# A change to a kernel

A Trainium2 kernel in Tile. Each change is traced through the code before it is run; then its result is given, and at the end why.

## The inputs

From the reference program:

~~~python
D_MODEL = 1024
BATCH = 1
SEQ = 1024
DEPTH = 1
HEAD_DIM = 64
ATT_GROUPS = ((128, 1), (512, 4), (2048, 16))
HEADS_PER_GROUP = 4
N_ATT_HEADS = HEADS_PER_GROUP * len(ATT_GROUPS)
ATT_WIDTH = N_ATT_HEADS * HEAD_DIM
ATT_MERGED = HEADS_PER_GROUP * HEAD_DIM
BLK = 128
POOL_WINDOWS = (2, 4, 8, 16)
POOL_GROUP_WIDTH = 3 * D_MODEL // 16
POOL_WIDTH = POOL_GROUP_WIDTH * len(POOL_WINDOWS)
D_FF = 4 * D_MODEL
N_IN = 3 * ATT_WIDTH + POOL_WIDTH + 2 * D_MODEL
NORM_EPS = 1e-6
ALIBI_MAX_BIAS = 8.0
GRID_W = 64
N_ATT_HEADS_2 = 8
ATT_HEAD_DIM = 64
D_ATT = N_ATT_HEADS_2 * ATT_HEAD_DIM
WIN_H_MAX = 8
WIN_W = 16
Q_BLOCK_W = 16
KV_BLOCK_W = Q_BLOCK_W + WIN_W
N_COL_BLOCKS = GRID_W // Q_BLOCK_W
D_REC = D_MODEL
N_REC_BLOCKS = 16
REC_BLOCK = D_REC // N_REC_BLOCKS
CONV_W = 4
LRU_C = 8.0
N_DIR = 2
D_FF_2 = 4 * D_MODEL
EPS = 1e-6
D_IN = 3 * D_ATT + 2 * D_REC + 2 * D_MODEL
SPLITS = [int(v) for v in np.cumsum([D_ATT, D_ATT, D_ATT, D_REC, D_REC, D_MODEL])]
def setup_inputs(seed=0):
    out = dict(first_inputs(seed))
    for name, value in second_inputs(seed + 1).items():
        if name != "x":
            out[name + "_2"] = value
    return out
def setup_inputs(seed=0):
    import zlib
    import numpy as np
    out = dict(_drawn_inputs(seed))
    spreads = {}
    factors = {'norm_mix_g': 4.162, 'norm_mlp_g': 3.072, 'rpb_2': 64.0, 'b_rg_a_2': 8.0, 'b_rg_i_2': 8.0}
    for name, (base, spread) in spreads.items():
        noise = np.random.default_rng([zlib.crc32(name.encode()), seed]).standard_normal(out[name].shape)
        drawn = base * np.exp(spread * noise) if base else spread * noise
        out[name] = __import__('jax').numpy.asarray(drawn.astype(out[name].dtype))
    for name, factor in factors.items():
        out[name] = (out[name] * factor).astype(out[name].dtype)
    return out
~~~

## The kernel

This version passes the check below. Parts that the changes do not touch are left out, as marked.

~~~python
from collections import deque
from contextlib import ExitStack
import numpy as np
import concourse.bacc as bacc
import concourse.bass as bass
import concourse.tile as tile
from concourse import mybir
from concourse.bass_utils import run_bass_kernel_spmd
F32 = mybir.dt.float32
F32R = mybir.dt.float32r
AF = mybir.ActivationFunctionType
ALU = mybir.AluOpType
P = 128
T = 1024
D = 1024
NC = D // P
H = 512
NEG = -1.0e30
BIG = 3.0e38
EPS = 1e-6
DIL = (1, 4, 16)
N_HID = 32
# ... lines 23 to 32 stand in the diff
RB_VAR = (0, 1, 1, 2)
CST = {}
_o = 0
for _n, _w in (
    ("g_mix", 8), ("g_mlp", 8), ("g_fin", 8), ("g_ln1", 8), ("g_ln2", 8), ("g_lnf", 8),
    ("pscale", 6), ("b_in", 44), ("conv_b", 8), ("conv_w", 32), ("b_rg", 32), ("lam", 16),
    ("invw", 6), ("cnt", 96), ("ident", 128),
):
    CST[_n] = (_o, _w)
    _o += _w
NCST = _o
GRP_IN = {0: (0, 1), 1: (0, 1, 2), 2: (1, 2), 3: (3, 4), 4: (3, 4, 5), 5: (4, 5)}
class Unit:
    def __init__(self, name, k0, kc, c0, cw):
        self.name, self.k0, self.kc, self.c0, self.cw = name, k0, kc, c0, cw
        self.n = kc * cw
        self.off = None
        self.keep = False
        self.early = 2
        self.parts = [self]
        self.raw = self.hi = self.lo = None
    def data(self, mats):
        m = mats[self.name]
        b = m[self.k0 * P:(self.k0 + self.kc) * P, self.c0:self.c0 + self.cw]
        return b.reshape(self.kc, P, self.cw).transpose(1, 0, 2).reshape(P * self.n)
    def h(self, k, c=0, w=P):
        return self.hi[:, k * self.cw + c:k * self.cw + c + w]
    def l(self, k, c=0, w=P):
        return self.lo[:, k * self.cw + c:k * self.cw + c + w]
class Quad:
    def __init__(self, name, k0, m0, slots):
        self.u = [Unit(name, k0, NC, (m0 + e) * P, P) for e in range(2)]
        self.slots = slots
    def quarters(self):
        a, b = self.u[0].raw, self.u[1].raw
        return a[:, :H], a[:, H:], b[:, :H], b[:, H:]
class Oper:
    def __init__(self, quad, i, first):
        self.quad, self.i, self.first = quad, i, first
        self.parts = []
        self.early = 6
        if first:
            self.parts = quad.u if i == 1 else []
        elif i in (1, 2):
            self.parts = [quad.u[i - 1]]
            if i == 2:
                self.early = 1
        self.hi = self.lo = None
class Job:
    def __init__(self, units, fn, rate=0.0, ahead=None):
        self.units, self.fn, self.rate, self.ahead = units, fn, rate, ahead
class Prog:
    def __init__(self):
        self.jobs = []
        self.rate = 0.0
    def job(self, units, fn, ahead=None):
        self.jobs.append(Job(units, fn, self.rate, ahead))
def f32(ap):
    return ap.bitcast(F32)
def half(x, a):
    return x[a] if isinstance(x, list) else x[:, a * H:(a + 1) * H]
class Kern:
    def __init__(self, tc, ins, out, es):
        self.tc, self.nc, self.ins, self.out = tc, tc.nc, ins, out
        nc = self.nc
        self.pc = es.enter_context(tc.tile_pool(name="pc", bufs=1))
        self.pw = es.enter_context(tc.tile_pool(name="pw", bufs=3))
        self.pz = es.enter_context(tc.tile_pool(name="pz", bufs=36))
        self.pd = es.enter_context(tc.tile_pool(name="pd", bufs=1, space=bass.MemoryType.DRAM))
# ... lines 102 to 105 left out
        self.hook_wait = 0
# ... lines 107 to 111 left out
        self.cst = self.pc.tile([P, NCST], F32, tag="cst", name="cst")
        self.ones = self.pc.tile([P, P], F32R, tag="ones", name="ones")
        self.gg = self.pc.tile([P, 8], F32, tag="gg", name="gg")
        self.rcol = self.pc.tile([P, 24], F32, tag="rcol", name="rcol")
        self.cpos = self.pc.tile([P, 16], F32, tag="cpos", name="cpos")
        self.cneg = self.pc.tile([P, 16], F32, tag="cneg", name="cneg")
        self.oscr = [self.pd.tile([T, 264], F32, tag=f"oscr{g}", name=f"oscr{g}") for g in range(3)]
        self.v2 = [self.pd.tile([T, 256], F32, tag=f"v2{i}", name=f"v2{i}") for i in range(2)]
        self.x1 = [self.pd.tile([P, T], F32, tag=f"x1{i}", name=f"x1{i}") for i in range(NC)]
        self.sgr = [self.pd.tile([P, T], F32, tag=f"sgr{i}", name=f"sgr{i}") for i in range(NC)]
        self.res = [self.pd.tile([P, T], F32, tag=f"res{i}", name=f"res{i}") for i in range(NC)]
        self.hidd = [self.pd.tile([P, T], F32, tag=f"hid{i}", name=f"hid{i}") for i in range(N_HID)]
        self.nop = 0
        self.rec = [self.pd.tile([P, T], F32, tag=f"rec{i}", name=f"rec{i}") for i in range(NC)]
    def c(self, name, i=0, n=1):
        o, _ = CST[name]
        return self.cst[:, o + i:o + i + n]
    def ident(self, k=P):
        o, _ = CST["ident"]
        return self.cst[:k, o:o + k]
    def z(self, dt=F32, nm="z"):
        return self.pz.tile([P, T], dt, tag="z", name=nm)
    def u(self, nm):
        return self.z(F32R, nm)
    def mm(self):
        return self.pm.tile([P, T], F32, tag="mm", name="mm")
    @staticmethod
    def parts(ps):
        if isinstance(ps, list):
            return [(slice(a * H, (a + 1) * H), x) for a, x in enumerate(ps)]
        return [(slice(0, T), ps)]
    def bank(self):
        return self.pb.tile([P, H], F32, tag="bk", name="bk")
    def phase(self, name, nt4=5):
        self.nt4 = nt4
        if self.phs is not None:
            self.phs.close()
        self.phs = ExitStack()
        if name is None:
            self.phs = None
            return
        self.ph = self.phs.enter_context(self.tc.tile_pool(name=name, bufs=1))
    def t4(self, dt=F32, nm="t4"):
        return self.ph.tile([P, T], dt, tag="t4", name=nm, bufs=self.nt4)
    def tick(self):
        self.credit += self.rate
        while self.credit >= 1.0:
            self.credit -= 1.0
            self.advance()
    def advance(self):
        for lane in self.bg:
            while lane:
                try:
                    next(lane[0])
                    break
# ... lines 167 to 170 left out
            self.advance()
        self.credit = 0.0
    def load(self, un):
        w = self.ins["w"]
        slots = un.quad.slots if isinstance(un, Oper) else ("raw",)
        for x in un.parts:
            where = slots[un.quad.u.index(x)] if isinstance(un, Oper) else "raw"
            if where == "raw":
                x.raw = self.pw.tile([P, x.n], F32, tag="raw", name="raw")
            else:
                x.raw = self.z(nm="wraw") if where == "z" else self.t4(nm="wraw")
            self.nc.sync.dma_start(x.raw, w[x.off:x.off + P * x.n].rearrange("(p n) -> p n", p=P))
    def split(self, un):
        nc = self.nc
        if isinstance(un, Oper):
            self.split_oper(un)
            return
        if un.keep:
            un.hi, un.lo = self.z(F32R, "kwh"), self.z(F32R, "kwl")
        else:
            un.hi = self.pw.tile([P, un.n], F32R, tag="whi", name="whi")
            un.lo = self.pw.tile([P, un.n], F32R, tag="wlo", name="wlo")
        nc.scalar.activation(un.hi, un.raw, AF.Copy)
        nc.vector.tensor_tensor(un.lo, un.raw, f32(un.hi), ALU.subtract)
    def split_oper(self, un):
        G = self.nc.gpsimd
        if self.nop % 2 == 0:
            self.op_hi = self.pw.tile([P, T], F32R, tag="whi", name="whi")
            self.op_lo = self.pw.tile([P, T], F32R, tag="wlo", name="wlo")
        sl = slice((self.nop % 2) * H, (self.nop % 2) * H + H)
        self.nop += 1
        un.hi, un.lo = self.op_hi[:, sl], self.op_lo[:, sl]
        i = un.i
        a11, a12, a21, a22 = (un.quad.quarters() if i > 1 or un.first
                              else (un.quad.u[0].raw[:, :H], None, None, None))
        self.hilo({1: a11, 2: a12, 3: a12, 4: a22, 5: a21, 6: a11, 7: a11}[i], un.hi, un.lo)
        if i == (1 if un.first else 2):
            G.tensor_tensor(a21, a21, a22, ALU.add)
            G.tensor_tensor(a11, a21, a11, ALU.subtract)
        if i == 2:
            G.tensor_tensor(a12, a12, a11, ALU.subtract)
        if i == 6:
            G.tensor_tensor(a11, a22, a11, ALU.subtract)
    def run(self, jobs):
        units = [u for j in jobs for u in j.units]
        nl = [0]
        def loads(upto):
            while nl[0] < min(upto, len(units)):
                self.load(units[nl[0]])
                nl[0] += 1
        def early():
            while nl[0] < len(units) and nl[0] - ns[0] < units[nl[0]].early:
                loads(nl[0] + 1)
        start = [0]
        for j in jobs:
            start.append(start[-1] + len(j.units))
        ns = [0]
        def splits(upto):
            while ns[0] < min(upto, len(units)):
                loads(ns[0] + 1)
                self.split(units[ns[0]])
                ns[0] += 1
        self.start(loads, splits)
        loads(3)
        for i, j in enumerate(jobs):
            ahead = j.ahead or (2 if self.hooks else 1)
            splits(start[min(i + 1 + ahead, len(jobs))])
            early()
            self.rate = j.rate
            j.fn()
    def dense(self, terms, pair=False):
        nc = self.nc
        ps = self.mm() if not pair else [self.bank(), self.bank()]
        dst = ps if pair else [ps[:, :H], ps[:, H:]]
        n = len(terms)
        for i, (wh, wl, xh, xl) in enumerate(terms):
            for q, (w, x) in enumerate(((wh, xh), (wh, xl), (wl, xh))):
                for a in range(2):
                    nc.tensor.matmul(
                        dst[a], w, half(x, a),
                        start=(i == 0 and q == 0), stop=(i == n - 1 and q == 2),
                    )
            self.tick()
            if self.hooks:
                self.hook_wait -= 1
                if self.hook_wait <= 0:
# ... lines 257 to 262 left out
    def norm_after(self, fn, n=NC):
        self.hooks.append(fn)
        self.hook_wait = n
    def evac(self, fn):
        if self.hooks:
            self.late.append(fn)
        else:
            fn()
    def lin(self, un, c, xs, pair=False):
        return self.dense([(un.h(k, c), un.l(k, c), *xs[k]) for k in range(un.kc)], pair)
    def scaled(self, t, ps, scale=None):
        for sl, x in self.parts(ps):
            if scale is None:
                self.nc.vector.tensor_tensor(t[:, sl], x, self.rstd[:, sl], ALU.mult)
            else:
                self.nc.vector.scalar_tensor_tensor(t[:, sl], x, scale, self.rstd[:, sl], ALU.mult, ALU.mult)
    def hilo(self, src, hi, lo):
        self.nc.scalar.activation(hi, src, AF.Copy)
# ... lines 281 to 286 stand in the diff
        uh, ul = self.u("uh"), self.u("ul")
        nc.scalar.activation(uh, h, AF.Copy, scale=g)
        nc.vector.scalar_tensor_tensor(ul, h, g, f32(uh), ALU.mult, ALU.subtract)
        self.us[c] = (uh, ul)
    def norm_u2(self, c, h, g):
        nc = self.nc
# ... lines 293 to 302 stand in the diff
            nc.vector.scalar_tensor_tensor(lo[a], half(h, a), g, f32(hi[a]), ALU.mult, ALU.subtract)
        self.us[c] = (hi, lo)
    def norm_sq(self, h, g2=None, eng=None):
        nc = self.nc
        for s in range(len(self.ssq)):
            sq = self.t4(nm="sq")
            if s == 0:
                nc.scalar.activation(sq, h, AF.Square)
            else:
                nc.scalar.activation(sq, h, AF.Square, scale=g2)
            if self.ssq[s] is None:
                self.ssq[s] = sq
            else:
                (eng or nc.gpsimd).tensor_tensor(self.ssq[s], self.ssq[s], sq, ALU.add)
    def sum_split(self, s=0):
        hi, lo = self.t4(F32R, "ah"), self.t4(F32R, "al")
        self.hilo(self.ssq[s], hi, lo)
        self.ssq[s] = (hi, lo)
    def token_sum(self, s=0):
# ... lines 322 to 324 left out
        hi, lo = self.ssq[s]
        pss = []
# ... lines 327 to 332 left out
    def rsqrt(self, dst, w, n=H):
        nc = self.nc
        V = nc.vector
# ... lines 336 to 340 left out
    def norm_finish(self):
        self.rstd = self.pc.tile([P, T], F32, tag="rstd", name="rstd")
        for a, ps in enumerate(self.token_sum()):
# ... lines 344 to 348 left out
        V = nc.vector
        v1 = self.z(nm="v1")
        for a, ps in enumerate(self.token_sum(0)):
            V.tensor_scalar(v1[:, a * H:(a + 1) * H], ps, 1.0 / D, EPS, ALU.mult, ALU.add)
        self.rstd = self.pc.tile([P, T], F32, tag="rstd", name="rstd")
        for a, ps in enumerate(self.token_sum(1)):
# ... lines 355 to 362 left out
        for _ in range(7):
# ... lines 364 to 394 left out
    def qk_job(self, un, dst, d, scale, key):
        nc = self.nc
        def fn():
            ps = self.lin(un, 0, self.us, pair=(d == 1 and key[0] == "k"))
            self.evac(lambda: ev(ps))
        def ev(ps):
            t = self.z(nm="qk")
            dst[key] = t
            if d == 1:
                self.scaled(t, ps, scale)
                return
            r = min(d, 8)
            o = t.rearrange("p (r i) -> p i r", r=r)
            i0 = ps.rearrange("p (i r) -> p i r", r=r)
            i1 = self.rstd.rearrange("p (i r) -> p i r", r=r)
            if scale is None:
# ... lines 411 to 416 stand in the diff
        def fn():
            for q in range(2):
                ps = self.mm()
                for j in range(4):
                    o = ps[:, j * 256:(j + 1) * 256]
                    for k in range(NC):
                        un, kk = uns[k // 4], k % 4
                        uh, ul = self.us[k]
                        th, tl = self.tok(uh, d, 4 * q + j), self.tok(ul, d, 4 * q + j)
                        nc.tensor.matmul(o, th, un.h(kk, 0, 256), start=(k == 0), stop=False)
                        nc.tensor.matmul(o, th, un.l(kk, 0, 256), start=False, stop=False)
                        nc.tensor.matmul(o, tl, un.h(kk, 0, 256), start=False, stop=(k == NC - 1))
                        if k % 2 == 1:
                            self.tick()
                store(q, ps)
# ... lines 432 to 443 left out
    def attn1(self, g, src):
# ... lines 445 to 455 left out
        def scores(t):
# ... lines 457 to 459 left out
            pss = []
# ... lines 461 to 467 left out
        def softmax(t, pss):
# ... lines 469 to 474 left out
            for h in range(2):
                hh = 2 * hp + h
                b1 = (hh + 1) * 256
                nc.vector.tensor_tensor_reduce(
                    out=s[:, h * w:(h + 1) * w], in0=pss[h][:, :w], in1=bias[:, b1 - w:b1],
                    scale=-1.0, scalar=BIG, op0=ALU.add, op1=ALU.min, accum_out=o[:, hh, 64:65])
# ... lines 481 to 521 left out
        pss = scores(0)
# ... lines 523 to 537 left out
        V = nc.vector
        self.at = [(self.z(F32R, "ath"), self.z(F32R, "atl")) for _ in range(2)]
        cs = {}
# ... lines 541 to 581 left out
        G, V = nc.gpsimd, nc.vector
# ... lines 583 to 612 left out
    def grp_job(self, un, half):
        nc = self.nc
        def fn():
            pr = self.pooled
            n = 0
            for m in range(3 * half, 3 * half + 3):
# ... lines 619 to 624 left out
                hi, lo = al(F32R, "pmh"), al(F32R, "pml")
# ... lines 626 to 634 left out
    def ga_jobs(self, ug, ua, m):
# ... lines 636 to 639 left out
        def fb():
# ... lines 641 to 649 left out
            if m >= 2:
# ... lines 651 to 653 left out
                lo = self.z(F32R, "pll")
# ... lines 655 to 677 left out
    def conv_merged(self, c):
        hi, lo = self.u("mh"), self.u("ml")
        self.hilo(self.merged[c], hi, lo)
        self.merged[c] = None
        self.mx.append((hi, lo))
    def resid_job(self, un, m, src, gname):
        nc = self.nc
        def fn():
# ... lines 686 to 690 left out
            if src is self.x1:
                nc.vector.scalar_tensor_tensor(h, h, self.c("g_fin", m), ps, ALU.mult, ALU.add)
# ... lines 693 to 695 left out
            if m == 0:
                self.phase("phM")
                self.norm_start()
            if m < 5:
                self.norm_u2(m, h, self.c(gname, m))
            self.norm_sq(h, eng=nc.vector if m == NC - 1 else None)
            nc.sync.dma_start(self.res[m], h)
            if m == NC - 1:
                self.sum_split()
                for c in range(5, NC):
# ... lines 706 to 711 stand in the diff
            if i == 1:
                self.bg[0].append(self.build_t(gname))
            ps = self.lin(un, 0, self.us, pair=pair)
            self.evac(lambda: ev(ps))
        def ev(ps):
            t = self.t4(nm="relu")
            for sl, x in self.parts(ps):
                nc.vector.scalar_tensor_tensor(t[:, sl], x, 0.0, self.rstd[:, sl], ALU.max, ALU.mult)
            nc.scalar.activation(t, t, AF.Square)
            nc.sync.dma_start(self.hidd[i], t)
        return fn
    def build_t(self, gname):
        nc = self.nc
        V, G = nc.vector, nc.gpsimd
# ... lines 726 to 760 left out
    def seven(self, un, b):
        nc = self.nc
        n = NC // 2
        ps = self.bank()
        for k in range(n):
            xh, xl = b(k)
            for q, (w, x) in enumerate(((un.hi, xh), (un.hi, xl), (un.lo, xh))):
                nc.tensor.matmul(
                    ps, w[:, k * P:(k + 1) * P], x, start=(k == 0 and q == 0), stop=(k == n - 1 and q == 2))
            self.tick()
        return ps
    def in_step(self, un, st, t, extra=None):
        nc = self.nc
        V, G, S = nc.vector, nc.gpsimd, nc.scalar
# ... lines 775 to 778 left out
        def fn():
# ... lines 780 to 784 left out
            s1, u2, u3, w = st["t0"][:, :H], st["t0"][:, H:], st["t1"][:, :H], st["t1"][:, H:]
            r0, r1 = self.rstd[:, :H], self.rstd[:, H:]
            c11, c12, c21, c22 = (half(st[h], a) for h in ("h0", "h1") for a in range(2))
# ... lines 788 to 824 left out
        self.hraw[b, k, e] = x
    def out_prep(self, b, i, k):
        G = self.nc.gpsimd
        if k % 2 == 0:
            self.ob[b, i, k // 2] = (self.u("obh"), self.u("obl"))
        sl = slice((k % 2) * H, (k % 2) * H + H)
        hi, lo = (x[:, sl] for x in self.ob[b, i, k // 2])
        b11, b12 = (half(self.hraw[b, k, 0], a) for a in range(2))
        if i > 1:
            b21, b22 = (half(self.hraw[b, k, 1], a) for a in range(2))
        self.hilo(b11 if i in (1, 7) else b12 if i == 5 else b21 if i in (2, 4) else b22, hi, lo)
        if i == 1:
            G.tensor_tensor(b12, b12, b11, ALU.subtract)
        elif i == 3:
            G.tensor_tensor(b22, b22, b12, ALU.subtract)
        elif i == 6:
            G.tensor_tensor(b11, b22, b11, ALU.subtract)
            G.tensor_tensor(b21, b21, b22, ALU.subtract)
    def out_step(self, un, b, p):
# ... lines 844 to 846 left out
        def operand(k):
            sl = slice((k % 2) * H, (k % 2) * H + H)
            return tuple(x[:, sl] for x in self.ob[b, i, k // 2])
        def fn():
# ... lines 851 to 868 left out
            sl = slice((p % 2) * H, (p % 2) * H + H)
            if b == 0:
                if p % 2 == 0:
                    self.xs[i, p // 2] = self.z(nm="xs")
                nc.scalar.activation(self.xs[i, p // 2][:, sl], ps, AF.Copy)
            else:
# ... lines 875 to 880 stand in the diff
        self.hidr[i] = x
    def hid_split(self, i):
        hi, lo = self.u("hh"), self.u("hl")
        self.hilo(self.hidr.pop(i), hi, lo)
        self.hidq[i] = (hi, lo)
    def hid_next(self, i0):
        for _ in range(12):
# ... lines 888 to 890 left out
        for _ in range(6):
# ... lines 892 to 896 left out
    def add_seven(self):
        V, G = self.nc.vector, self.nc.gpsimd
# ... lines 899 to 914 left out
    def ff_out_job(self, un, m2, blk, last, cb):
        nc = self.nc
        def fn():
            if m2 == 0:
                if blk == N_BLK * 2:
                    self.load_res(range(4, NC))
                    self.bg[0].append(self.add_seven())
                    self.bg[1].append(self.hid_next(HB * (blk + 1)))
                else:
                    self.drain()
                self.hid = [self.hidq.pop(HB * blk + k) for k in range(HB)]
            for e in range(2):
                m = 2 * m2 + e
                ps = self.lin(un, e * P, self.hid)
                nc.vector.tensor_tensor(self.h[m], ps, self.h[m], ALU.add)
                if last:
                    cb(m)
        return fn
    def ff(self, pr, w1, w2, gname, cb):
        pr.rate = 1.0
# ... lines 935 to 947 left out
        pairs = [(Quad(w1, 0, N_IN0 + 2 * n, ("raw", "z")), {}) for n in range(nq)]
        tail = {2: [(self.out_load, (0, k, 0)) for k in range(4)],
                5: [(self.out_prep, (0, 1, 0))],
                7: [(self.out_load, (0, k, 1)) for k in range(4)] + [(self.out_prep, (0, 1, 1))],
                4: [(self.out_prep, (0, 1, 2))], 3: [(self.out_prep, (0, 1, 3))]}
        for n, i in order:
            quad, st = pairs[n]
# ... lines 955 to 963 stand in the diff
                    steps.append((un, self.out_step(un, b, p)))
        for n, (un, fn) in enumerate(steps):
            left = len(steps) - n
            pr.job([un], fn, 4 if left >= 4 else (3, 2, 2)[3 - left])
        nb = N_HID // HB
        for blk in range(2 * N_BLK, nb):
            last = blk == nb - 1
            if last and cb is None:
                uns = [Unit(w2, blk * HB, HB, m2 * 2 * P, 2 * P) for m2 in range(NC // 2)]
                for un in uns:
                    un.keep = True
                for span in ((0, 512), (512, 768), (768, 1024)):
                    for m2, un in enumerate(uns):
# ... lines 977 to 981 left out
    def ff_end_job(self, un, m2, blk, span):
        nc = self.nc
        V, G, S = nc.vector, nc.gpsimd, nc.scalar
        n = span[1] - span[0]
        sl = slice(*span)
        def fn():
# ... lines 988 to 990 left out
            for e in range(2):
# ... lines 992 to 994 left out
                for k in range(HB):
                    xh, xl = self.hid[k]
# ... lines 997 to 1013 left out
    def sum_sq(self, m, n):
        V, G = self.nc.vector, self.nc.gpsimd
# ... lines 1016 to 1023 left out
    def finish(self, acc, sq, span):
# ... lines 1025 to 1029 left out
        ps = self.bank()
# ... lines 1031 to 1039 left out
        for c in range(NC):
            if c % 2 == 0:
                yield
                res = self.z(nm="res").rearrange("p (c t) -> p c t", c=2)[:, :, :n]
            h = self.h[c][:, span[0]:span[1]]
            eng = nc.gpsimd if c % 4 == 3 else nc.vector
# ... lines 1046 to 1055 left out
        def fn():
            ps = self.lin(un, 0, self.us, pair=(bi in (4, 5)))
            self.evac(lambda: ev(ps))
        def ev(ps):
            t = self.z(nm="qk2")
            self.scaled(t, ps)
            if scale is None:
                nc.vector.tensor_scalar(t, t, self.c("b_in", bi), None, ALU.add)
            else:
                tq = self.z(nm="q2")
                for g in range(2):
                    sl = slice(g * H, (g + 1) * H)
                    nc.vector.tensor_scalar(
                        tq[:, sl].rearrange("p (n r c) -> p r n c", n=4, r=8),
                        t[:, sl].rearrange("p (r n c) -> p r n c", r=8, n=4),
                        self.c("b_in", bi), scale, ALU.add, ALU.mult)
                t = tq
            dst[key] = t
# ... lines 1074 to 1101 left out
        ns = len(steps)
# ... lines 1103 to 1169 left out
        ps = scores(0)
# ... lines 1171 to 1188 left out
        V = nc.vector
# ... lines 1190 to 1195 left out
        nc.scalar.activation(e, e, AF.Exp, scale=-1.0)
# ... lines 1197 to 1224 left out
    def lru_front(self, c, zt, y):
        nc = self.nc
        V, G, S = nc.vector, nc.gpsimd, nc.scalar
        raw = self.ph.tile([P, 512], F32, tag="rgr", name="rgr", bufs=1)
# ... lines 1229 to 1243 left out
        uh, ul = self.z(F32R, "uch"), self.z(F32R, "ucl")
# ... lines 1245 to 1252 left out
        for _ in range(4):
# ... lines 1254 to 1277 left out
    def lru_back(self, c, gy, aa, ii):
        nc = self.nc
        V, G, S = nc.vector, nc.gpsimd, nc.scalar
# ... lines 1281 to 1309 left out
    def grec_job(self, un, m):
        nc = self.nc
        def fn():
            t = self.z(nm="sgr")
            self.scaled(t, self.lin(un, 0, self.us))
            nc.sync.dma_start(self.sgr[m], t)
        return fn
    def gatt_jobs(self, ug, ua, m):
        nc = self.nc
        def fa():
            if m == 0:
                at, self.att2 = self.att2, []
                for x in at:
                    pr2 = self.u("ah2"), self.u("al2")
                    self.hilo(x, *pr2)
                    self.att2.append(pr2)
            t = self.merged[m] = self.z(nm="mixed")
            self.scaled(t, self.lin(ug, 0, self.us))
            self.sig(t, self.c("b_in", 28 + m))
# ... lines 1329 to 1363 stand in the diff
        self.uc = [None] * NC
        self.att2 = []
        self.fin = []
        qkv = [dict() for _ in range(3)]
# ... lines 1368 to 1379 stand in the diff
                if g == 0:
                    self.rcols(range(3))
                    self.phase("phA")
                vf()
                self.bg[0].append(self.attn1(g, qkv[g]))
                if g == 2:
                    self.bg[0].append(self.combine1())
            pr.job(uns, vfn)
        pr.rate = 0.9
        for c in range(6):
            un = Unit("w_in", 0, NC, 2304 + P * c, P)
            pr.job([un], self.pool_job(un, c))
# ... lines 1392 to 1400 left out
        for half in range(2):
# ... lines 1402 to 1407 left out
        xs = [self.ins["x"][m * P:(m + 1) * P, :] for m in range(NC)]
# ... lines 1409 to 1425 left out
        for hh in range(2):
# ... lines 1427 to 1433 left out
            uns = [Unit("w_in_2", 4 * i, 4, 1024 + 256 * hh, 256) for i in range(2)]
# ... lines 1435 to 1445 left out
        pr.rate = 1.5
        for m in range(NC):
            un = Unit("w_in_2", 0, NC, 4608 + P * m, P)
            if m == 6:
                pr.rate = 1.0
                for c in range(NC):
                    uu = Unit("w_in_2", 0, NC, 1536 + P * c, P)
                    uy = Unit("w_in_2", 0, NC, 2560 + P * c, P)
                    if c == 0:
                        pr.job([], self.lru_phase)
                    self.uy_jobs(pr, uu, uy, c)
            pr.job([un], self.grec_job(un, m))
        pr.rate = 1.0
        later = []
        for m in range(NC):
            un = Unit("w_in_2", 0, NC, 3584 + P * m, P)
            ja, jb = self.gatt_jobs(un, Unit("w_att_o", 0, 4, P * m, P), m)
            pr.job([ja[0]], ja[1])
            later.append(jb)
# ... lines 1465 to 1500 stand in the diff
def _alibi():
    slopes = (np.float32(2.0) ** (np.float32(-8.0) * (np.arange(12, dtype=np.float32) + np.float32(1.0))
                                  / np.float32(12))).astype(np.float32)
    i = np.arange(P)[:, None]
    j = np.arange(2 * P)[None, :]
    steps = P + i - j
    out = np.full((3, P, 4, 2 * P), NEG, np.float32)
    for g, d in enumerate(DIL):
# ... lines 1509 to 1579 left out
def kernel(**inputs):
# ... lines 1581 to 1591 left out
    ins = {n: nc.dram_tensor("in_" + n, v.shape, F32, kind="ExternalInput").ap() for n, v in arrays.items()}
    out = nc.dram_tensor("out", (D, T), F32, kind="ExternalOutput").ap()
    mats = _mats(a)
    with tile.TileContext(nc) as tc, ExitStack() as es:
        with tc.manual_schedule():
            k = Kern(tc, ins, out, es)
            jobs = k.program()
# ... lines 1599 to 1605 stand in the diff
                        packed.append(x.data(mats))
            arrays["w"] = np.concatenate(packed)
            ins["w"] = nc.dram_tensor("in_w", (off,), F32, kind="ExternalInput").ap()
            k.run(jobs)
            k.phase(None)
    r = run_bass_kernel_spmd(nc, [{"in_" + n: v for n, v in arrays.items()}], core_ids=[0])
    return np.ascontiguousarray(r.results[0]["out"].T)[None]
~~~

## The check

Each version is built for the chip and then run in the instruction-level simulator with its race detector on. The run must end, and the outputs must be finite and agree with the reference within bounds. A version can fail by a data race, a semaphore race, a deadlock, NaN or inf, wrong values, a read of memory that it has not written, or a refusal by the build. The simulator fills memory that was never written with NaN and refuses most reads of bytes that still belong to an earlier tile. Tile gives a tile its slot at its first write; tiles of one tag take their slots in the order in which the code first writes them, while other ready work may be reordered; a deadlock over slots is found when the kernel is built.

## Change 1, to the kernel above

~~~diff
--- before.py
+++ after.py
@@ -23,10 +23,14 @@
 HB = 4
 N_IN0 = 4
 N_LEAD = 2
-H0, H1, H2 = 16, 8, 8
+H0, H1, H2 = 21, 8, 8
+N_WARM = 8
+PIECES = (slice(0, 2 * P), slice(2 * P, 4 * P), slice(4 * P, 8 * P))
 N_BLK = 3
 SEVEN_IN = (1, 2, 6, 5, 7, 4, 3)
 SEVEN_OUT = (1, 2, 3, 5, 6, 7, 4)
+SLOTS = (("raw", "raw"), ("raw", "t4"), ("t4", "t4"), ("t4", "t4"))
+SLOTS_Z = (("raw", "raw"), ("raw", "z"), ("z", "z"), ("z", "z"))
 WINDOWS = (2, 4, 8, 16)
 COL0 = (0, 8, 24, 40)
 COLN = (24, 32, 32, 24)
@@ -281,6 +285,7 @@
         self.nc.vector.tensor_tensor(lo, src, f32(hi), ALU.subtract)
     def norm_start(self, nsum=1):
         self.us = [None] * NC
+        self.u2 = {}
         self.ssq = [None] * nsum
     def norm_u(self, c, h, g):
         nc = self.nc
@@ -293,10 +298,11 @@
         if c >= NC // 2:
             self.norm_u(c, h, g)
             return
-        if c % 2 == 0:
-            self.u2 = [self.u("u2") for _ in range(4)]
+        if c // 2 not in self.u2:
+            self.u2[c // 2] = [self.u("u2") for _ in range(4)]
+        u2 = self.u2[c // 2]
         sl = slice((c % 2) * H, (c % 2) * H + H)
-        hi, lo = [x[:, sl] for x in self.u2[:2]], [x[:, sl] for x in self.u2[2:]]
+        hi, lo = [x[:, sl] for x in u2[:2]], [x[:, sl] for x in u2[2:]]
         for a in range(2):
             nc.scalar.activation(hi[a], half(h, a), AF.Copy, scale=g)
         for a in range(2):
@@ -411,6 +417,25 @@
                 nc.vector.tensor_tensor(o, i0, i1, ALU.mult)
             else:
                 nc.vector.scalar_tensor_tensor(o, i0, scale, i1, ALU.mult, ALU.mult)
+        return fn
+    def first_job(self, dst):
+        nc = self.nc
+        def fn():
+            pss = [self.mm() for _ in range(2)]
+            for k in range(NC):
+                xh, xl = self.us[k]
+                for un, ps in zip(self.first, pss):
+                    for q, (w, x) in enumerate(((un.h(k), xh), (un.h(k), xl), (un.l(k), xh))):
+                        for a in range(2):
+                            nc.tensor.matmul(
+                                half(ps, a), w, half(x, a),
+                                start=(k == 0 and q == 0), stop=(k == NC - 1 and q == 2))
+                    self.tick()
+                    self.hook_wait -= 1
+            for c, ps in enumerate(pss):
+                t = self.z(nm="qk")
+                dst["q", c] = t
+                self.evac(lambda t=t, ps=ps: self.scaled(t, ps, 0.125))
         return fn
     def v_job(self, uns, store, d, g):
         nc = self.nc
@@ -706,6 +731,59 @@
                     self.norm_u2(c, self.h[c], self.c(gname, c))
                 self.norm_after(self.norm_finish, H1)
         return fn
+    def h_load(self, m, src):
+        self.h[m] = self.z(nm="h")
+        self.nc.sync.dma_start(self.h[m], src[m])
+    def resid_ev(self, src, gname):
+        nc = self.nc
+        V, G, S = nc.vector, nc.gpsimd, nc.scalar
+        def first(m, a, y):
+            x = half(self.h[m], a)
+            if src is self.x1:
+                V.scalar_tensor_tensor(x, x, self.c("g_fin", m), y, ALU.mult, ALU.add)
+            else:
+                V.tensor_tensor(x, x, y, ALU.add)
+        def norm(m):
+            if m == 0:
+                self.norm_start()
+            h = self.h[m]
+            self.norm_u2(m, h, self.c(gname, m))
+            self.norm_sq(h, eng=V if m == NC - 1 else None)
+            nc.sync.dma_start(self.res[m], h)
+            if m == NC - 1:
+                self.sum_split()
+                self.norm_after(self.norm_finish, H1)
+        def ev(i, p, ps):
+            u = self.half_u(i, p)
+            m0, m1 = 2 * p, 2 * p + 1
+            if i == 1:
+                if p == 0:
+                    self.phase("phM")
+                S.activation(u, ps, AF.Copy)
+                first(m0, 0, ps)
+                return
+            c11, c12 = half(self.h[m0], 0), half(self.h[m0], 1)
+            if i == 2:
+                V.tensor_tensor(c11, ps, c11, ALU.add)
+                self.h_load(m1, src)
+                return
+            c21, c22 = half(self.h[m1], 0), half(self.h[m1], 1)
+            if i == 3:
+                first(m0, 1, ps)
+            elif i == 5:
+                V.tensor_tensor(c12, ps, c12, ALU.add)
+                first(m1, 1, ps)
+            elif i == 6:
+                V.tensor_tensor(u, ps, u, ALU.add)
+                G.tensor_tensor(c12, c12, u, ALU.add)
+            elif i == 7:
+                V.tensor_tensor(u, ps, u, ALU.add)
+                G.tensor_tensor(c22, c22, u, ALU.add)
+                self.todo.append(lambda: (first(m1, 0, u), norm(m0)))
+            else:
+                V.tensor_tensor(c21, ps, c21, ALU.add)
+                norm(m1)
+        return ev
     def ff_in_job(self, un, i, pair, gname):
         nc = self.nc
         def fn():
@@ -875,6 +953,35 @@
                 x = self.xs[i, p // 2][:, sl]
                 nc.vector.tensor_tensor(x, ps, x, ALU.add)
         return fn
+    def block(self, pr, w, b, slots, ev, after):
+        quads = [Quad(w, 0, 2 * p, slots[p]) for p in range(4)]
+        n = 28
+        for i in SEVEN_OUT:
+            for p in range(4):
+                un = Oper(quads[p], i, False)
+                pr.job([un], self.block_step(un, b, p, ev, after), 4 if n >= 4 else (3, 2, 2)[3 - n])
+                n -= 1
+    def block_step(self, un, b, p, ev, after):
+        i = un.i
+        j = SEVEN_OUT.index(i)
+        def operand(k):
+            sl = slice((k % 2) * H, (k % 2) * H + H)
+            return tuple(x[:, sl] for x in self.ob[b, i, k // 2])
+        def fn():
+            ps = self.seven(un, operand)
+            todo, self.todo = self.todo, []
+            for x in todo:
+                x()
+            if j < 6:
+                self.out_prep(b, SEVEN_OUT[j + 1], p)
+            elif after:
+                after(p)
+            ev(i, p, ps)
+        return fn
+    def half_u(self, i, p):
+        if i == 1 and p % 2 == 0:
+            self.uu[p // 2] = self.z(nm="uu")
+        return self.uu[p // 2][:, (p % 2) * H:(p % 2) * H + H]
     def hid_load(self, i):
         x = self.z(nm="hraw")
         self.nc.sync.dma_start(x, self.hidd[i])
@@ -955,9 +1062,8 @@
             extra = before_out(tail[i]) if n == nq - 1 and i in tail else None
             un = Oper(quad, i, True)
             steps.append((un, self.in_step(un, st, N_IN0 + 2 * n, extra)))
-        slots = (("raw", "raw"), ("raw", "t4"), ("t4", "t4"), ("t4", "t4"))
         for b in range(N_BLK):
-            quads = [Quad(w2, NC * b, 2 * p, slots[p]) for p in range(4)]
+            quads = [Quad(w2, NC * b, 2 * p, SLOTS[p]) for p in range(4)]
             for i in SEVEN_OUT:
                 for p in range(4):
                     un = Oper(quads[p], i, False)
@@ -1329,35 +1435,68 @@
         def fb():
             if m == 0:
                 self.drain()
-                self.rx, self.mx = [], []
+                self.phase("phR")
             t = self.merged[m]
-            rt = self.t4(nm="rl")
+            rt = self.z(nm="hraw")
             nc.sync.dma_start(rt, self.rec[m])
+            self.hraw["rec", m % 4, m // 4] = rt
             ps = self.lin(ua, 0, self.att2)
             nc.vector.tensor_tensor(t, ps, t, ALU.mult)
-            hi, lo = self.u("rh"), self.u("rl")
-            self.hilo(rt, hi, lo)
-            self.rx.append((hi, lo))
+            if m >= 4:
+                self.out_prep("rec", 1, m - 4)
         return (ug, fa), (ua, fb)
-    def rec_job(self, un, m):
-        nc = self.nc
-        def fn():
-            t = self.t4(nm="sg")
+    def rec_ev(self, i, p, ps):
+        nc = self.nc
+        V, G, S = nc.vector, nc.gpsimd, nc.scalar
+        u = self.half_u(i, p)
+        c = self.rc
+        def gate(m):
+            self.sgt[m] = t = self.z(nm="sg")
             nc.sync.dma_start(t, self.sgr[m])
             self.sig(t, self.c("b_in", 36 + m))
-            ps = self.lin(un, 0, self.rx)
-            nc.vector.tensor_tensor(t, ps, t, ALU.mult)
-            nc.vector.tensor_tensor(self.merged[m], self.merged[m], t, ALU.add)
-            hi, lo = self.u("xh"), self.u("xl")
-            self.hilo(self.merged[m], hi, lo)
-            self.merged[m] = None
-            self.mx.append((hi, lo))
-        return fn
+        def done(m, a):
+            x, t = half(c[m], a), half(self.sgt[m], a)
+            V.tensor_tensor(x, x, t, ALU.mult)
+            G.tensor_tensor(half(self.merged[m], a), half(self.merged[m], a), x, ALU.add)
+        if i == 1:
+            S.activation(u, ps, AF.Copy)
+            return
+        if i == 2:
+            c[2 * p] = self.z(nm="rc")
+        if i == 5:
+            c[2 * p + 1] = self.z(nm="rc")
+        c0, c1 = c[2 * p], c.get(2 * p + 1)
+        if i == 2:
+            V.tensor_tensor(half(c0, 0), ps, u, ALU.add)
+        elif i == 3:
+            S.activation(half(c0, 1), ps, AF.Copy)
+        elif i == 5:
+            V.tensor_tensor(half(c0, 1), ps, half(c0, 1), ALU.add)
+            S.activation(half(c1, 1), ps, AF.Copy)
+            self.todo.append(lambda: gate(2 * p))
+        elif i == 6:
+            V.tensor_tensor(u, ps, u, ALU.add)
+            G.tensor_tensor(half(c0, 1), half(c0, 1), u, ALU.add)
+            self.todo.append(lambda: (done(2 * p, 0), done(2 * p, 1)))
+        elif i == 7:
+            V.tensor_tensor(u, ps, u, ALU.add)
+            G.tensor_tensor(half(c1, 1), half(c1, 1), u, ALU.add)
+            self.todo.append(lambda: (gate(2 * p + 1), done(2 * p + 1, 1)))
+        else:
+            V.tensor_tensor(half(c1, 0), ps, u, ALU.add)
+            done(2 * p + 1, 0)
+    def rec_after(self, p):
+        if p == 0:
+            for m in range(NC):
+                self.hraw["o2", m % 4, m // 4] = self.merged[m]
+        self.out_prep("o2", 1, p)
+        self.h_load(2 * p, self.x1)
     def program(self):
         pr = Prog()
         self.h = [None] * NC
         self.hid = [None] * HB
         self.hidr, self.hidq, self.hraw, self.ob, self.xs, self.todo = {}, {}, {}, {}, {}, []
+        self.rc, self.sgt, self.uu = {}, {}, {}
         self.pooled = [None] * 6
         self.pms = [None] * 6
         self.merged = [None] * NC
@@ -1368,12 +1507,16 @@
         pr.rate = 0.0
         for g in range(3):
             pr.rate = (1.0, 0.85, 0.85)[g]
-            for c in range(2):
-                un = Unit("w_in", 0, NC, 256 * g + P * c, P)
-                pr.job([un], self.qk_job(un, qkv[g], DIL[g], 0.125, ("q", c)))
+            uns = [Unit("w_in", 0, NC, 256 * g + P * c, P) for c in range(2)]
+            if g == 0:
+                self.first = uns
+                pr.job([], self.first_job(qkv[g]), 1)
+            else:
+                for c, un in enumerate(uns):
+                    pr.job([un], self.qk_job(un, qkv[g], DIL[g], 0.125, ("q", c)))
             for c in range(2):
                 un = Unit("w_in", 0, NC, 768 + 256 * g + P * c, P)
-                pr.job([un], self.qk_job(un, qkv[g], DIL[g], None, ("k", c)))
+                pr.job([un], self.qk_job(un, qkv[g], DIL[g], None, ("k", c)), 1 if (g, c) == (0, 0) else None)
             uns = [Unit("w_in", 4 * i, 4, 1536 + 256 * g, 256) for i in range(2)]
             vf = self.v_job(uns, self.v_store1(qkv[g], g), DIL[g], g)
             def vfn(vf=vf, g=g):
@@ -1465,36 +1608,62 @@
         for u, f in later:
             pr.job([u], f)
         pr.rate = 0.0
-        for m in range(NC):
-            un = Unit("w_rec_o", 0, NC, P * m, P)
-            pr.job([un], self.rec_job(un, m))
-        for m in range(NC):
-            un = Unit("w_out_2", 0, NC, P * m, P)
-            pr.job([un], self.resid_job(un, m, self.x1, "g_ln2"))
+        self.block(pr, "w_rec_o", "rec", SLOTS, self.rec_ev, self.rec_after)
+        self.block(pr, "w_out_2", "o2", SLOTS_Z, self.resid_ev(self.x1, "g_ln2"), None)
         self.ff(pr, "w_ff1", "w_ff2", "g_ln2", None)
         return pr.jobs
     def start(self, loads, splits):
         nc = self.nc
-        loads(1)
-        nc.sync.dma_start(self.cst, self.ins["cst"])
         nc.vector.memset(f32(self.ones), 1.0)
+        warm = self.bank()
+        for _ in range(N_WARM):
+            nc.tensor.matmul(warm[:, :P], f32(self.ones), f32(self.ones), start=True, stop=True)
         self.phase("ph0")
         self.norm_start()
-        xs = []
-        for c in range(NC):
-            x = self.z(nm="x")
-            nc.sync.dma_start(x, self.ins["x"][c * P:(c + 1) * P, :])
-            xs.append(x)
-            if c == 3:
-                loads(2)
-        splits(1)
-        for c in range(NC):
+        g = CST["g_mix"][1]
+        uns = self.first
+        for un in uns:
+            un.raw = self.pw.tile([P, un.n], F32, tag="raw", name="raw")
+            un.hi = self.pw.tile([P, un.n], F32R, tag="whi", name="whi")
+            un.lo = self.pw.tile([P, un.n], F32R, tag="wlo", name="wlo")
+        xs = [self.z(nm="x") for _ in range(NC)]
+        w = self.ins["w"]
+        def x_in(c, sl=slice(0, T)):
+            nc.sync.dma_start(xs[c][:, sl], self.ins["x"][c * P:(c + 1) * P, sl])
+        def w_in(un, p):
+            src = w[un.off:un.off + P * un.n].rearrange("(p n) -> p n", p=P)
+            nc.sync.dma_start(un.raw[:, PIECES[p]], src[:, PIECES[p]])
+        def w_split(un, p):
+            sl = PIECES[p]
+            self.hilo(un.raw[:, sl], un.hi[:, sl], un.lo[:, sl])
+        nc.sync.dma_start(self.cst[:, :g], self.ins["cst"][:, :g])
+        w_in(uns[0], 0)
+        x_in(0, slice(0, H))
+        x_in(0, slice(H, T))
+        w_in(uns[1], 0)
+        x_in(1)
+        for p, cs in ((1, (2, 3)), (2, (4, 5, 6, 7))):
+            for un in uns:
+                w_in(un, p)
+            for c in cs:
+                x_in(c)
+        nc.sync.dma_start(self.cst[:, g:], self.ins["cst"][:, g:])
+        w_split(uns[0], 0)
+        uh, ul = self.u("uh"), self.u("ul")
+        self.us[0] = (uh, ul)
+        gm = self.c("g_mix", 0)
+        for a in range(2):
+            nc.scalar.activation(half(uh, a), half(xs[0], a), AF.Copy, scale=gm)
+            nc.vector.scalar_tensor_tensor(half(ul, a), half(xs[0], a), gm, f32(half(uh, a)), ALU.mult, ALU.subtract)
+        w_split(uns[1], 0)
+        for c in range(1, NC):
+            if c in (2, 4):
+                for un in uns:
+                    w_split(un, c // 2)
             self.norm_u(c, xs[c], self.c("g_mix", c))
-            if c == 5:
-                splits(2)
         def squares():
             for c in range(NC):
-                self.norm_sq(xs[c], eng=nc.vector if c % 2 else nc.gpsimd)
+                self.norm_sq(xs[c], eng=nc.vector)
                 yield
         self.bg[0].append(squares())
         self.norm_after(self.norm_finish, H0)
@@ -1599,7 +1768,7 @@
             off = 0
             packed = []
             for j in jobs:
-                for u in j.units:
+                for u in (k.first if j is jobs[0] else j.units):
                     for x in u.parts:
                         x.off = off
                         off += P * x.n
~~~

### Trace

1. The diff, in order.
 - Constants: `H0` 16 to 21, `N_WARM`, `PIECES`, `SLOTS`, `SLOTS_Z`.
 - `norm_start`/`norm_u2`: `self.u2` becomes a dict keyed by `c // 2` (tag z).
 - `first_job`: two `mm` PSUM tiles, both q columns interleaved over k.
 - `h_load`, `resid_ev`: residual and norm on a seven-product block.
 - `block`, `block_step`, `half_u`: Oper jobs, `ob`, `uu` tiles.
 - `ff`: `slots` becomes `SLOTS`.
 - `fb`, `rec_ev`, `rec_after`: phase `phR`, `rt` in z, `rc`, `sgt`.
 - `program`: the first job has no units; two blocks replace 16 jobs.
 - `start`: warm matmuls, piecewise loads and splits. Packing uses `k.first` for job 0.

2. Start. `g = CST["g_mix"][1]` is 8 and g_mix has offset 0, so `cst[:, :8]` holds every scale that `norm_u` reads. The rest is loaded later in the same function. PIECES cover columns 0:256, 256:512 and 512:1024, so k 0-1, 2-3, 4-7. `w_split(un, c // 2)` at c = 2 and 4 gives pieces 1 and 2, and piece 0 is split separately. All 1024 columns of raw, hi and lo are written for both units. The warm matmuls read `ones` after its memset and write 128 columns of one bank, fp32, each with start=True; nobody reads them.

3. Weight offsets. Are the first units packed? `k.first if j is jobs[0] else j.units`: job 0 is `first_job`, the first `pr.job` call printed, so both units get `off` and data before `run`. They are not in `run`'s unit list, so `loads(3)` loads k0, k1 and v0. Raw has 3 slots: f0, f1, k0, then k1 takes f0's slot and v0 takes f1's. Both were released by splits already issued.

4. whi/wlo, 3 slots. Job 0 has ahead 1: `splits(start[2])` = 1 unit, so f0, f1, k0. Job 1 has ahead 1 and splits k1, which waits for the matmuls of `first_job`, earlier on PE. Job 2, hooks empty by then, splits v0 and v1: k1, v0, v1. It fits.

5. Hook. `first_job` subtracts 16 from 21, leaving 5, and never fires. The k0 dense fires at its fifth term. Its `pair` takes two `bk` banks, the two `mm` tiles take four banks, and `token_sum` takes more. Does that fit? The pool bufs and the body of `token_sum` are left out (lines 102-105, 322-332). Two mm tiles leave four banks, enough for the pair and two sums if pb holds four. No printed line contradicts this. The eight `squares` steps have run by tick 8 at rate 1.0. The late evacuations read `self.rstd` when called, with `t` and `ps` bound as defaults.

6. Accumulation groups in `first_job`: each half of an mm tile is 2 KiB, one bank, with one start (k=0, q=0) and one stop. The Trainium skill's PSUM page says a first matmul clears the bits of its own bank only; four groups lie in four banks, so the interleaving is harmless.

7. Algebra of the seven products. Weights: S1=a21+a22, S2=S1-a11, S4=a12-S2, S3=a22-S2. Operands: T1=b12-b11, T2=b22-T1, T3=T2-b11, and b21-T2. In `rec_ev`: c11=P2+P1; c12=P3+P5+(P1+P6); c22=P5+(P1+P6+P7); c21=P4+(P1+P6+P7), where P4 uses the negated T4. These are Winograd's sums. `resid_ev` adds the same terms onto x once per quarter: 11 at i=1, 12 at i=3, 22 at i=5, 21 in the todo of i=7. All match.

8. Could the o2 block read `merged` too early? In `fn`, `after(p)` precedes `ev`. At (4,0) it reads merged[0], finished by the todos of i=6. At (4,1) it reads merged[1], whose half 1 came from the todo of i=7 and half 0 from `ev(4,0)`. At (4,3) it reads merged[3], finished by `ev(4,1)`. merged[4..7] are first read at the preparation of i=2, after `ev(4,3)`. The order holds.

9. z slots, 36, rec block. At (5,2): merged 8, hraw 8, ob5 4, ob6 4, uu 2, rc 7, sgt 2 = 35. At (5,3) the last `seven` of i=5 frees ob5. At (6,0): merged 8, hraw 8, ob6 4, uu 2, rc 8, sgt 4 = 34, then `out_prep(…, 7, 0)` adds 2: exactly 36. The same call reads hraw[0,0] for the last time. At (6,1) `done(0, …)` frees sgt[0] and rc[0], and at (6,2) two more go before two ob tiles come. At (4,p) the sum is about 32 with four h and two weight tiles. Could att2 or `us` still be alive? att2's last reader is the last `fb`, `us`'s is the last `fa`; both precede. It just fits.

10. z slots, o2 block. At (5,3): merged 8, h 8, ob at most 8, uu 2, weights 5 = 31. At (7,2): h 8, merged 2, ob 8, uu 2, weights 1, u2 8 = 29. At (4,3): u tiles 16, ob 4, uu 2, h at most 8 = 30. No shortage.

11. Other tags. `SLOTS` uses three raw and five t4; `phase("phR")` gives five t4. The t4 loads are first traced at `fb(4)`, after `phR` opens at `fb(0)` behind `drain()`. `phM` opens in `ev(1,0)` of o2, when every rec split has been issued, and o2's `SLOTS_Z` puts nothing in t4. Operand pairs: five Opers in flight span three whi tiles at any parity; at the o2 tail, aheads 4,3,2,2 give at most two pair tiles plus one unit, or one plus two: 3.

12. Norm order. m runs 0,2,4,6 in the todos of i=7, then 1,3,5,7. The todo of (7,3) runs in (4,0) before `norm(1)`. m=0 starts and m=7 ends with `sum_split`. The dict keeps `u2[0]` and `u2[1]` apart, so c=1 fills the other halves of c=0's tiles, and c=3 those of c=2. Without the dict, c=1 would have met c=2's tiles.

13. Engine legality. GpSimd reads `u`, h, rc and merged, all SBUF; PSUM operands go to V or S, at most one per V instruction, as the PSUM page of the Trainium skill requires. `u` still holds U3 when the todo and i=4 read it.

14. Weighing: no certain fault was found. The riskiest new access is the ob7 allocation at (6,0) with 36 of 36 z slots, closed by the preceding `seven` of (5,3) that freed ob5. Next is the mid-dense `token_sum`, which rests on unprinted bank counts. The forecast is a pass.

Verdict before the run: it passes the check (chance of passing: 77 in 100).

### Result

The version deadlocked.

~~~text
DeadlockException: Deadlock detected!
Tile raw_15535 (needed by I-15536, InstDMACopy from kernel.py::186) is waiting for a slot of tag 'raw' (without tag= or offset=, a tile's tag is its name) of pool 'pw' (bufs=3); all of that tag's slots are held by raw_15497, raw_15531, raw_15533.
If the tiles on a line above must be live at the same time, raise bufs= for their tag or give some of them another tag.
  line 1764, in kernel: with tile.TileContext(nc) as tc, ExitStack() as es:
~~~

## Trying a fix

A `raw` load waits while `raw_15497`, `raw_15531` and `raw_15533` hold all three slots. The place is the end of the `w_att_o` units, before `self.block(pr, "w_rec_o", ...)`. With ahead 1, job 4 of `later` leaves units 6 and 7 unsplit. Unit 6 was loaded one job before. `early` now loads unit 7, then Oper (1,0), whose limit is 6, then (1,1): a fourth unsplit `raw`, traced before unit 6's split. The distance from 15497 to 15531 equals the instructions and tiles of job 3's body with one load and one split. Placing the block behind plain units set it off. The limit counts units, not raw tiles. A repair must count the unsplit raw tiles inside `early`; that also covers the entry from o2 into `ff`, likely exposed too, since its order is left out.

~~~diff
--- before.py
+++ after.py
@@ -223,6 +223,11 @@
                 self.load(units[nl[0]])
                 nl[0] += 1
+        def raws(un):
+            if not isinstance(un, Oper):
+                return len(un.parts)
+            return sum(un.quad.slots[un.quad.u.index(x)] == "raw" for x in un.parts)
         def early():
-            while nl[0] < len(units) and nl[0] - ns[0] < units[nl[0]].early:
+            while (nl[0] < len(units) and nl[0] - ns[0] < units[nl[0]].early
+                   and sum(raws(u) for u in units[ns[0]:nl[0] + 1]) <= 3):
                 loads(nl[0] + 1)
         start = [0]
~~~

At job 4 the loads stop at units 6, 7 and (1,0), exactly three. Job 5 splits unit 6 before (1,1) is loaded. The new test refuses only a load that would make four unsplit raw tiles, so it needs no extra space. The block's own raw use then stays at three. The risk lies in what the deadlock hid: 36 of 36 z slots at (6,0), or values in the two blocks. Chance of passing: 75 in 100.

The patched version passed the check.

The run confirms that bounding unsplit raw tiles at the entry to `w_rec_o` lets the build finish and the check pass; the patched version was not run on a chip. The patch cures the fault and keeps the change, giving up only some load lookahead, such as one job for (1,1). That the `ff` entry was exposed is a guess, since its order is left out, and no run tested it alone. The count omits tiles that already split Opers still hold. Counting inside `early` is also not the only possible repair, as the try says it must be: an `early` of 2 on the block's first Opers would hold back the same loads at this entry.

## Why change 1 failed

The rule is that every raw tile loaded ahead keeps its slot at least until its unit is split, so where that split must wait for work behind the waiting load, the tiles of unsplit units must fit `bufs=3`. It comes from the `raw` tag of pool `pw` and from the place of the slot wait: `early` runs after the job's `splits`, so the split that would free a slot is emitted only by the next job. The message shows that the build takes this as a deadlock; that `manual_schedule` keeps code order there is likely.

Before the change `w_rec_o` and `w_out_2` were Units, whose lookahead of 2 kept them within the tag. The quads of `w1` in `ff` have the slots `("raw", "z")`, so each puts one tile in the tag.

On a chip. The build stops while the instructions are being ordered, so no program exists and nothing reaches a chip.

The trace in hindsight. Step 11 went wrong in what it drew from "`SLOTS` uses three raw and five t4". It counted the block's own tiles and took the tag as empty on entry. The trace did not run `early` across the change from Units to Opers, although step 3 counted raw slots at the start of the program.

The deciding facts were printed: the two `early` values and the argument of `splits` in `run`.

Step 14 therefore named the z slots and the PSUM banks as the risks and missed the tag that failed. The z totals in steps 9 and 10 did not decide this result, and the patched version passed with the z tiles and the banks as the change left them.

To carry over. When units with a longer load lookahead come after ordinary units, run the prefetch loop over the last ordinary and first new units, and count the loaded tiles whose last reader is not yet emitted against the tag's `bufs`, not just the new block's own tiles.
